# A change to a kernel

A Trainium2 kernel in raw Bass. Each change is traced through the code before it is run; then its result is given, and at the end why.

## The inputs

From the reference program:

~~~python
D_MODEL = 1024
BATCH = 1
SEQ = 1024
DEPTH = 2
GRID_W = 64
CTX_LEN = 256
RET_HEADS = 8
RET_DK = 64
RET_DV = 64
QK_WIDTH = RET_HEADS * RET_DK
RET_WIDTH = RET_HEADS * RET_DV
CONV_CH = 512
CONV_WIDTH = 31
MIX_WIDTH = RET_WIDTH + CONV_CH
D_FF = 4 * D_MODEL
CHUNK = 128
ROPE_BASE = 10000.0
LN_EPS = 1e-5
DEEPNORM_ALPHA = (2 * DEPTH) ** 0.25
DEEPNORM_BETA = (8 * DEPTH) ** -0.25
Q_OFF = 0
K_OFF = Q_OFF + QK_WIDTH
V_OFF = K_OFF + QK_WIDTH
G_OFF = V_OFF + RET_WIDTH
A_OFF = G_OFF + RET_WIDTH
B_OFF = A_OFF + CONV_CH
IN_WIDTH = B_OFF + CONV_CH
kernel_name = 'hybrid_retention_conformer_dit'
_drawn_inputs = setup_inputs
def setup_inputs(seed: int = 0) -> dict:
    key = jax.random.key(seed)
    ks = jax.random.split(key, 22)
    f32 = jnp.float32
    def nrm(k, shape, s):
        return jax.random.normal(k, shape, f32) * s
    base_rate = jnp.log(-jnp.log1p(-(2.0 ** (-5.0 - jnp.arange(RET_HEADS, dtype=f32)))))
    v_scale = jnp.ones((IN_WIDTH,), f32).at[V_OFF:G_OFF].set(DEEPNORM_BETA)
    return {
        'x': nrm(ks[0], (BATCH, SEQ, D_MODEL), 1.0),
        'c': nrm(ks[1], (BATCH, D_MODEL), 1.0),
        'ctx': nrm(ks[2], (BATCH, CTX_LEN, D_MODEL), 1.0),
        'c_ctx': nrm(ks[3], (D_MODEL,), 1.0),
        'w_ada': nrm(ks[4], (DEPTH, D_MODEL, 6 * D_MODEL), 0.5 * D_MODEL ** -0.5),
        'b_ada': nrm(ks[5], (DEPTH, 6 * D_MODEL), 0.01),
        'w_in': nrm(ks[6], (DEPTH, D_MODEL, IN_WIDTH), D_MODEL ** -0.5) * v_scale,
        'ret_log_rate_fwd': base_rate + nrm(ks[7], (DEPTH, RET_HEADS), 0.1),
        'ret_log_rate_bwd': base_rate + nrm(ks[8], (DEPTH, RET_HEADS), 0.1),
        'ret_gn_w': 1.0 + nrm(ks[9], (DEPTH, RET_WIDTH), 0.02),
        'ret_gn_b': nrm(ks[10], (DEPTH, RET_WIDTH), 0.02),
        'conv_w': nrm(ks[11], (DEPTH, CONV_WIDTH, CONV_CH), CONV_WIDTH ** -0.5),
        'conv_b': nrm(ks[12], (DEPTH, CONV_CH), 0.02),
        'conv_ln_w': 1.0 + nrm(ks[13], (DEPTH, CONV_CH), 0.02),
        'conv_ln_b': nrm(ks[14], (DEPTH, CONV_CH), 0.02),
        'w_out': nrm(ks[15], (DEPTH, MIX_WIDTH, D_MODEL), DEEPNORM_BETA * MIX_WIDTH ** -0.5),
        'ln1_w': 1.0 + nrm(ks[16], (DEPTH, D_MODEL), 0.02),
        'ln1_b': nrm(ks[17], (DEPTH, D_MODEL), 0.02),
        'w_ff1': nrm(ks[18], (DEPTH, D_MODEL, D_FF), D_MODEL ** -0.5),
        'w_ff2': nrm(ks[19], (DEPTH, D_FF, D_MODEL), DEEPNORM_BETA * D_FF ** -0.5),
        'ln2_w': 1.0 + nrm(ks[20], (DEPTH, D_MODEL), 0.02),
        'ln2_b': nrm(ks[21], (DEPTH, D_MODEL), 0.02),
    }
def setup_inputs(seed=0):
    import zlib
    import numpy as np
    out = dict(_drawn_inputs(seed))
    spreads = {}
    factors = {'b_ada': 6.312,
     'ret_log_rate_fwd': 22.648,
     'ret_log_rate_bwd': 22.712,
     'ret_gn_w': 41.925,
     'ret_gn_b': 41.938,
     'conv_b': 8.0,
     'conv_ln_w': 34.129,
     'conv_ln_b': 34.402}
    for name, (base, spread) in spreads.items():
        noise = np.random.default_rng([zlib.crc32(name.encode()), seed]).standard_normal(out[name].shape)
        drawn = base * np.exp(spread * noise) if base else spread * noise
        out[name] = jnp.asarray(drawn.astype(out[name].dtype))
    for name, factor in factors.items():
        out[name] = (out[name] * factor).astype(out[name].dtype)
    return out
~~~

## The kernel

This version passes the check below. Parts that the changes do not touch are left out, as marked.

~~~python
from contextlib import ExitStack
import numpy as np
import concourse.bass as bass
from concourse import mybir
from concourse.alu_op_type import AluOpType as ALU
F32 = mybir.dt.float32
F32R = mybir.dt.float32r
ACT = mybir.ActivationFunctionType
AX = mybir.AxisListType
P = 128
D = 1024
KT = D // P
DEPTH = 2
CTX_TILES, LAT_TILES = 2, 8
NT = CTX_TILES + LAT_TILES
# ... lines 16 to 25 left out
ALPHA = float((2 * DEPTH) ** 0.25)
# ... lines 27 to 34 left out
def tiles_of(layer):
    return list(range(0 if layer < DEPTH - 1 else CTX_TILES, NT))
def chunks_of(layer):
    lat = [(CTX_TILES, 4), (CTX_TILES + 4, 4)]
    return ([(0, CTX_TILES)] if layer < DEPTH - 1 else []) + lat
# ... lines 40 to 49 left out
def mix_in_plan(layer):
# ... lines 51 to 61 left out
        return max(n for n, st in enumerate(steps) if st[:2] == (kind, group[1]))
# ... lines 63 to 70 left out
    while n < len(steps) or posts or len(valued) < PAIRS * len(tiles) or pieces or finished or stored:
# ... lines 72 to 82 left out
        now = ready[:1] if ready and ready[0] in scored else []
# ... lines 84 to 119 left out
        room = 3 * width
# ... lines 121 to 162 left out
def layer_counts(l):
    n = len(tiles_of(l))
    runs = len(chunks_of(l))
    conv_steps, q_tiles, ret_steps = 4 * runs, PAIRS * NT, PAIRS * n
# ... lines 167 to 182 stand in the diff
        rot_part=4 * q_tiles, rot_done=2 * q_tiles,
        z_done=2 * n, z_read=2 * n)
# ... lines 185 to 195 left out
def build(nc, x, c, ctx, c_ctx, w_ada, b_ada, w_in, rate_f, rate_b, gn_w, gn_b, conv_w, conv_b,
          cln_w, cln_b, w_out, ln1_w, ln1_b, w_ff1, w_ff2, ln2_w, ln2_b, const_cols, const_rope, out):
    es = ExitStack()
    with es:
# ... lines 200 to 202 left out
        def sem(name):
            return es.enter_context(nc.semaphore(name))
# ... lines 205 to 208 left out
        x_d = nc.dram_tensor("residual_rows", (LAT_TILES * P, D), F32, kind="Internal").ap()
# ... lines 210 to 215 left out
        w_lo = sb("w_lo", [P, 4, UNIT], F32R)
# ... lines 217 to 223 stand in the diff
            state = [at]
# ... lines 225 to 235 left out
        keep = carver(0, KEEP)
        ident = keep(P)
        expo = keep(4)
        neg_half = keep(16)
# ... lines 240 to 247 left out
        modc = keep(4, 2, KT)
        bn = keep(2, 12)
        mv = keep(2, 2)
        rs = keep(2, 1)
        shift = keep(2, 1)
# ... lines 253 to 258 stand in the diff
        m = carver(XA, WORK)
# ... lines 260 to 288 left out
        ln1_rows = work[:, YA + P + 3 * D:YA + P + 5 * D].rearrange("p (a b) -> p a b", b=D)
# ... lines 290 to 294 left out
        ln2_rows = ada_whole
# ... lines 296 to 299 left out
        banks = [es.enter_context(nc.psum_tensor(f"bank{i}", [P, 512], F32)) for i in range(8)]
# ... lines 301 to 307 left out
        raw_in = [sem(f"raw_in{i}") for i in range(2)]
        w_high, w_ready, w_used = sem("w_high"), sem("w_ready"), sem("w_used")
        const_in, half_set = sem("const_in"), sem("half_set")
        cond_in, cond_ready = sem("cond_in"), sem("cond_ready")
        x_in = [sem(f"x_in{i}") for i in range(3)]
        ada_first_in = [sem(f"ada_first_in{i}") for i in range(8)]
        piece_in, bias_in = sem("piece_in"), sem("bias_in")
        ada_used, ada_row, ada_st, mod_turned = sem("ada_used"), sem("ada_row"), sem("ada_st"), sem("mod_turned")
        dve_chain, out_st, w_gated = sem("dve_chain"), sem("out_st"), sem("w_gated")
        x_st = sem("x_st")
        counts, pairs = layer_counts(0)
        S = {name: sem(name) for name in counts}
        S.update({name: [sem(f"{name}{i}") for i in range(2)] for name in pairs})
        def counted_before(l):
            base = {name: 0 for name in S}
            for before in range(l):
                for part in layer_counts(before):
                    for name, count in part.items():
                        base[name] += count
            return base
        BEFORE = [counted_before(l) for l in range(DEPTH)]
# ... lines 329 to 416 left out
        def split_low(pool, l, u):
            un = l * LAYER_UNITS + u
            pool.wait_ge(w_high, un + 1)
            s = slot_of(l, u)
            nc.gpsimd.tensor_tensor(slot(s, 1), raw[:, un % 2, :], slot(s, 0).bitcast(F32), ALU.subtract).then_inc(w_ready, 1)
# ... lines 422 to 425 left out
        def project(pe, l, u0, t, out_ps, first_tile, last_tile, done, part=slice(0, 512)):
# ... lines 427 to 443 left out
        N_IN0 = len(in_chunks(0, 0))
# ... lines 445 to 452 left out
        def last_block(l):
            chunks, T = chunks_of(l), tiles_of(l)
            seq = [("hidden", 0), ("hidden", 1)]
# ... lines 456 to 460 left out
        def by_vector(ln, j):
            return j % 2 == 1
        def beside_ln1(l):
            T, k, turns = tiles_of(l), 0, []
            items = in_chunks(l, 1)
# ... lines 466 to 472 stand in the diff
            return turns
# ... lines 474 to 481 left out
        def cond_of(t):
# ... lines 483 to 491 stand in the diff
            lat = 2 * REACH + CTX_TILES * P
            runs = [(CTX_TILES * P, 512, lat), (CTX_TILES * P + 512, 512, lat + 512)]
            return ([(0, CTX_TILES * P, 0)] if l < DEPTH - 1 else []) + runs
        def has_query(l, t):
            return t in tiles_of(l)
        def queries_before(l, q):
            return sum(has_query(l, i % NT) for i in range(q))
        def row_of(l, p, t):
            T = tiles_of(l)
# ... lines 501 to 503 left out
        def _(sp):
# ... lines 505 to 518 left out
                    sp.dma_start(ada_bias_rows(s, q), b_ada[l, j * D + q * 2 * P:j * D + (q + 1) * 2 * P].partition_broadcast(2)).then_inc(bias_in, 16)
            def modulation(l, which, done):
# ... lines 521 to 529 stand in the diff
                for i, r in enumerate((cln_w, cln_b)):
                    sp.dma_start(cln[:, i, :], r[l].rearrange("(k p) -> p k", p=P)).then_inc(S["conv_in"], 16)
                for ct in range(4):
                    sp.dma_start(cw[:, ct, :], conv_w[l, :, ct * P:(ct + 1) * P].rearrange("w p -> p w")).then_inc(S["conv_in"], 16)
# ... lines 534 to 539 left out
            sp.dma_start(X[:, 0:CTX_TILES, :], ctx.rearrange("a (t p) d -> p (a t) d", p=P)).then_inc(x_in[0], 16)
            for i, (t0, nt) in enumerate(chunks_of(DEPTH - 1)):
                rows_at = slice((t0 - CTX_TILES) * P, (t0 - CTX_TILES + nt) * P)
                sp.dma_start(X[:, t0:t0 + nt, :], x[0, rows_at, :].rearrange("(t p) d -> p t d", p=P)).then_inc(x_in[i + 1], 16)
            for l in range(DEPTH):
                s0, T = BEFORE[l], tiles_of(l)
                n = len(T)
                if l == 0:
# ... lines 548 to 554 stand in the diff
                if l:
                    sp.wait_ge(x_st, 32)
                sp.dma_start(dist, const_cols[:, P:3 * P].rearrange("p (a b) -> p a b", b=P)).then_inc(S["rope_in"], 16)
                sp.dma_start(rope, const_rope).then_inc(S["rope_in"], 16)
                if l == 0:
                    sp.wait_ge(mod_turned, ADA_FIRST)
                    ada_bias_load(ADA_FIRST)
                def rows_of(j):
                    t = T[j]
                    sp.dma_start(X[:, t, 0:512], o_d[l, t * P:(t + 1) * P, :]).then_inc(S["o_in"][j % 2], 16)
# ... lines 565 to 571 left out
                for a in plan:
                    if a[0] == "evac" and steps[a[1]][0] == "Q":
                        _, p, t = steps[a[1]]
# ... lines 575 to 578 left out
                    if a[0] == "values":
                        _, p, t, late = a
# ... lines 581 to 594 left out
                    if a[0] == "taps":
                        _, ct, a0, a1 = a
# ... lines 597 to 611 left out
                def residual(j):
                    t = T[j]
                    sp.wait_ge(S["mixtr_done"], s0["mixtr_done"] + j + 1)
                    if j >= 2:
                        sp.wait_ge(S["z_read"], s0["z_read"] + j - 1)
# ... lines 617 to 620 left out
                    else:
                        src = x[0, (t - CTX_TILES) * P:(t - CTX_TILES + 1) * P, :]
                    sp.dma_start(X[:, t, :], src).then_inc(S["res_in"][j % 2], 16)
                for i, r in enumerate((gn_w, gn_b)):
                    sp.dma_start(rows[:, i, :], r[l].partition_broadcast(P)).then_inc(S["rows_in"], 16)
# ... lines 626 to 631 stand in the diff
                    sp.wait_ge(S["mix_a"], s0["mix_a"] + j - 1)
                    gates_of(j)
                    residual(j - 2)
                residual(n - 2)
                residual(n - 1)
                for cd in range(2):
# ... lines 638 to 646 stand in the diff
                            sp.dma_start(ada_whole[:, i, :], w_ada[l + 1, (k + i) * P:(k + i + 1) * P, bass.ds(s * D, D)]).then_inc(piece_in, 32)
                    def ada_section(s, last):
# ... lines 649 to 675 left out
        def _(pe):
# ... lines 677 to 686 left out
            def transpose_step(l, which, j):
                s0, base = BEFORE[l], N_IN0 * which
                t0, n, k = in_chunks(l, which)[j]
# ... lines 690 to 697 left out
            for l in range(DEPTH):
# ... lines 699 to 702 left out
                def project_step(i):
# ... lines 704 to 710 left out
                    t0, nt = chunks_of(l)[t]
# ... lines 712 to 733 left out
                for a in plan:
# ... lines 735 to 759 left out
                    elif a[0] == "scores":
                        _, p, t, late = a
# ... lines 762 to 769 left out
                    elif a[0] == "values":
                        _, p, t, late = a
# ... lines 772 to 831 left out
                def hidden(b, ci, first, halves=(0, 1)):
                    t0, nt = chunks[ci]
# ... lines 834 to 900 left out
        def _(act):
# ... lines 902 to 915 left out
            def modulate_step(l, which, j):
                s0, base = BEFORE[l], N_IN0 * which
                t0, n, k = in_chunks(l, which)[j]
# ... lines 919 to 921 left out
                nc.scalar.activation(stream, stream, ACT.Identity,
                                     bias=modc[:, 2 * which, cd, k:k + 1], scale=modc[:, 2 * which + 1, cd, k:k + 1]).then_inc(S["mod_in"], 1)
            for l in range(DEPTH):
# ... lines 925 to 929 left out
                act.wait_ge(S["one_added"], s0["one_added"] + 1)
                for j in range(N_IN0):
                    if l == 0 and j in (KT, KT + 4):
                        load(l, 2 + (j > KT))
                    if l and j in (4, 12):
                        load(l, 2 + (j > 4))
                    modulate_step(l, 0, j)
                if l:
                    act.wait_ge(x_st, 32)
                act.wait_ge(S["split_in"], s0["split_in"] + N_IN0)
                steps, plan = PLANS[l]
                qn, bs, as_ = ([sum(st[0] == kind for st in steps[:i]) for i in range(len(steps) + 1)] for kind in "QBA")
                R = len(conv_ranges(l))
                act.wait_ge(S["zero_set"], s0["zero_set"] + 1)
                if l == 0:
                    ada_piece_load(ADA_FIRST, 0)
                for a in plan:
                    if a[0] == "load":
                        load(l, a[1])
                    elif a[0] == "ada_load":
                        _, s, k = a
# ... lines 951 to 957 stand in the diff
                        nc.scalar.activation(q_dec[:, :, 0], decay[:, 0, :], ACT.Exp, scale=expo[:, 0:1])
                        nc.scalar.activation(q_dec[:, :, 1], decay[:, 1, :], ACT.Exp, scale=expo[:, 1:2])
                        nc.scalar.activation(k_dec_raw[:, :, 0], decay[:, 0, :], ACT.Exp, scale=expo[:, 2:3])
                        nc.scalar.activation(k_dec_raw[:, :, 1], decay[:, 1, :], ACT.Exp, scale=expo[:, 3:4])
# ... lines 962 to 965 left out
                        act.wait_ge(S["mask_arg"], s0["mask_arg"] + 1)
                        nc.scalar.activation(masks, masks, ACT.Exp).then_inc(S["mask_exp"], 1)
                    elif a[0] == "evac":
# ... lines 969 to 979 left out
                        else:
# ... lines 981 to 983 left out
                            own = slice(0 if has_query(l, t) else P, 2 * P)
# ... lines 985 to 1008 left out
                    elif a[0] == "scores":
                        _, p, t, late = a
# ... lines 1011 to 1018 left out
                    elif a[0] == "values":
                        _, p, t, late = a
# ... lines 1021 to 1028 left out
                for st in range(n + 2):
# ... lines 1030 to 1034 left out
                    if j >= 0:
# ... lines 1036 to 1038 left out
                        for k in range(4):
                            turned = banks[1][:, k * P:(k + 1) * P]
# ... lines 1041 to 1053 left out
                    if 0 <= j < n:
                        act.wait_ge(S["cn_shift"], s0["cn_shift"] + j + 1)
                        nc.scalar.activation(X[:, T[j], 512:D], banks[4 + j % 2][:, :], ACT.Identity,
                                             bias=shift[:, j % 2, :], scale=rs[:, j % 2, :]).then_inc(S["cnorm"], 1)
# ... lines 1058 to 1062 left out
                load(l, IN_UNITS + OUT_UNITS + 1)
                act.wait_ge(S["one_added"], s0["one_added"] + 2)
# ... lines 1065 to 1070 stand in the diff
                HB, YB = 2 * len(chunks), 2 * n
                u0 = l * LAYER_UNITS + IN_UNITS + OUT_UNITS
                def hidden(b, j, first=False):
                    nt = chunks[j // 2][1]
# ... lines 1075 to 1077 left out
                    nc.scalar.activation(relu[:, j % 2, 0:nt * P], banks[j % 2][:, 0:nt * P], ACT.Relu).then_inc(S["relu_done"], 1)
# ... lines 1079 to 1093 left out
                for ci, (t0, nt) in enumerate(chunks):
                    if ci == 0:
                        load(l, IN_UNITS + OUT_UNITS + 2)
                    if ci == len(chunks) - 1:
                        for i in range(KT * ci, KT * (ci + 1)):
                            modulate_step(l, 1, i)
# ... lines 1100 to 1108 stand in the diff
                        hidden(b, j)
                    next_weights(b, [*rest_of(b + 1), mlp_unit_parts(l, b + 2, 0)])
                more = l + 1 < DEPTH
# ... lines 1112 to 1114 left out
                seq = last_block(l)
                for p in range(len(seq) + 1):
                    if p < len(seq) and seq[p][0] == "hidden":
                        hidden(NBLK - 1, seq[p][1])
                    if p and seq[p - 1][0] == "share":
                        normalise(l, "ln2", seq[p - 1][1])
                    if more and p - seq.index(("hidden", HB - 1)) in (0, 2):
# ... lines 1122 to 1127 stand in the diff
            pool.wait_ge(half_set, 1)
# ... lines 1129 to 1136 stand in the diff
                nc.gpsimd.memset(diag_both, 0.0).then_inc(S["zero_set"], 1)
                steps, plan = PLANS[l]
                q = 0
                for a in plan:
                    if a[0] == "load":
                        split_low(pool, l, a[1])
                    elif a[0] == "evac" and steps[a[1]][0] == "Q":
                        _, p, t = steps[a[1]]
                        if q == 0:
                            pool.wait_ge(S["rope_in"], s0["rope_in"] + 32)
                            pool.wait_ge(S["kdec_done"], s0["kdec_done"] + 1)
# ... lines 1148 to 1175 left out
                for st in range(n + 1):
                    j = st - 1
                    if j >= 0:
# ... lines 1179 to 1186 left out
                        pool.wait_ge(S["silu_g"], s0["silu_g"] + j + 1)
                        nc.gpsimd.tensor_tensor(o, o, g_in[:, j % 2, :], ALU.mult).then_inc(S["mix_a"], 1)
                    if st < n:
                        pool.wait_ge(S["cn_var"], s0["cn_var"] + st + 1)
                        if st >= 2:
                            pool.wait_ge(S["cnorm"], s0["cnorm"] + st - 1)
                        nc.gpsimd.tensor_tensor(rs[:, st % 2, :], mv[:, st % 2, 1:2], neg_half[:, 0:1], ALU.pow).then_inc(S["cn_pow"], 1)
                        pool.wait_ge(S["gn_var"], s0["gn_var"] + st + 1)
                        nc.gpsimd.tensor_tensor(gstat[:, st % 2, 2 * HEADS:], gstat[:, st % 2, HEADS:2 * HEADS], neg_half[:, 0:HEADS], ALU.pow).then_inc(S["gn_pow"], 1)
                    if st in (1, 2):
# ... lines 1197 to 1223 stand in the diff
                    nc.gpsimd.tensor_tensor(raw[:, un % 2, :], raw[:, un % 2, :], gate2[:, 0, :], ALU.mult).then_inc(w_gated, 1)
                if l:
                    pool.wait_ge(S["gate2_in"], s0["gate2_in"] + 32)
                for u in (2, 3):
# ... lines 1228 to 1233 stand in the diff
                        if l and sl >= 2:
                            gate_weights(b, un)
                        pool.wait_ge(w_high, b * 4 + (un + 1))
                        nc.gpsimd.tensor_tensor(slot(mlp_slot(l, sl), 1), raw[:, un % 2, :], slot(mlp_slot(l, sl), 0).bitcast(F32), ALU.subtract).then_inc(w_ready, 1)
# ... lines 1238 to 1244 stand in the diff
            def link(ins):
                chained[0] += 1
                ins.then_inc(dve_chain, 1)
                dve.wait_ge(dve_chain, chained[0])
# ... lines 1249 to 1257 left out
            def split_step(l, which, j):
                s0, base = BEFORE[l], N_IN0 * which
                t0, n, k = in_chunks(l, which)[j]
                cols = slice(t0 * P, (t0 + n) * P)
                m32 = tr_bank(which, j)[:, 0:n * P]
                dve.wait_ge(S["mod_in"], s0["mod_in"] + base + j + 1)
                nc.vector.tensor_copy(x_hi[:, k, cols], m32).then_inc(S["hi_in"], 1)
                dve.wait_ge(S["hi_in"], s0["hi_in"] + base + j + 1)
                nc.vector.tensor_tensor(x_lo[:, k, cols], m32, x_hi[:, k, cols].bitcast(F32), ALU.subtract).then_inc(S["split_in"], 1)
            def row_stats(par, t, done):
                for half in range(2):
                    nc.vector.bn_stats(bn[:, par, 6 * half:6 * half + 6], X[:, t, half * 512:(half + 1) * 512]).then_inc(dve_chain, 1)
                chained[0] += 2
                dve.wait_ge(dve_chain, chained[0])
                link(nc.vector.bn_aggr(mv[:, par, :], bn[:, par, :]))
                nc.vector.tensor_scalar(mv[:, par, 1:2], mv[:, par, 1:2], EPS, None, ALU.add).then_inc(done, 1)
# ... lines 1274 to 1279 stand in the diff
                    xt = X[:, tiles_of(l)[j], :]
                    nc.vector.tensor_tensor(xt, xt, ln_rows[:, 0, :], ALU.mult).then_inc(S[ln + "_x"], 1)
            for l in range(DEPTH):
                s0, T = BEFORE[l], tiles_of(l)
                n = len(T)
                for s in range(0 if l else ADA_FIRST):
                    dve.wait_ge(mod_turned, s + 1)
                    turned = banks[s][:, 0:2 * P].rearrange("p (b q r) -> p b q r", b=2, r=32)[:, :, :, 0:2].rearrange("p b q c -> p c q b")
                    columns = modc[:, s, :, :].rearrange("p c (q b) -> p c q b", b=2)
                    last = nc.vector.tensor_scalar(columns, turned, float(s), None, ALU.add)
                if l == 0:
                    last.then_inc(S["one_added"], 1)
# ... lines 1292 to 1298 stand in the diff
                link(nc.vector.memset(u_t[:, :, UT - REACH:UT], 0.0))
                steps, plan = PLANS[l]
                qn, bs, as_ = ([sum(st[0] == kind for st in steps[:i]) for i in range(len(steps) + 1)] for kind in "QBA")
# ... lines 1302 to 1305 left out
                for a in plan:
                    if a[0] == "evac" and steps[a[1]][0] == "A":
                        i = a[1]
                        _, ct, r = steps[i]
                        t0, nt = chunks_of(l)[r]
# ... lines 1311 to 1321 left out
                        nc.vector.tensor_scalar(k_dec, k_dec_raw, K_SCALE, None, ALU.mult).then_inc(S["kdec_done"], 1)
# ... lines 1323 to 1331 left out
                    elif a[0] == "scan":
                        p = a[1]
                        base = 2 * NT * p
# ... lines 1335 to 1344 left out
                    elif a[0] == "scores":
                        _, p, t, late = a
# ... lines 1347 to 1351 left out
                    elif a[0] == "values":
                        _, p, t, late = a
# ... lines 1354 to 1369 left out
                    elif a[0] == "taps":
                        _, ct, a0, a1 = a
# ... lines 1372 to 1402 left out
                    nc.vector.scalar_tensor_tensor(X[:, T[j], 0:512], X[:, T[j], 0:512], ALPHA, z, ALU.mult, ALU.add).then_inc(S["z_read"], 1)
                def centre(j):
                    par = j % 2
                    o, mean, _, _ = heads_of(j)
# ... lines 1407 to 1409 left out
                    nc.vector.tensor_tensor(o, o, mean.unsqueeze(2).to_broadcast([P, HEADS, DK]), ALU.subtract).then_inc(S["gn_cent"], 1)
# ... lines 1411 to 1413 left out
                    nc.vector.tensor_scalar(mv[:, par, 1:2], mv[:, par, 1:2], EPS, None, ALU.add).then_inc(S["cn_var"], 1)
# ... lines 1415 to 1421 left out
                def variance(j):
                    _, _, var, _ = heads_of(j)
                    dve.wait_ge(S["sq_done"], s0["sq_done"] + j + 1)
                    link(nc.vector.tensor_reduce(var, sq.rearrange("p (h e) -> p h e", h=HEADS), AX.X, ALU.add))
                    nc.vector.tensor_scalar(var, var, 1.0 / DK, EPS, ALU.mult, ALU.add).then_inc(S["gn_var"], 1)
                def scale_heads(j):
                    o, _, _, rstd = heads_of(j)
                    dve.wait_ge(S["cn_pow"], s0["cn_pow"] + j + 1)
                    nc.vector.scalar_tensor_tensor(shift[:, j % 2, :], mv[:, j % 2, 0:1], -1.0, rs[:, j % 2, :], ALU.mult, ALU.mult).then_inc(S["cn_shift"], 1)
                    dve.wait_ge(S["gn_pow"], s0["gn_pow"] + j + 1)
                    nc.vector.tensor_tensor(o, o, rstd.unsqueeze(2).to_broadcast([P, HEADS, DK]), ALU.mult).then_inc(S["gn_norm"], 1)
# ... lines 1433 to 1435 left out
                for st in range(1, n + 4):
# ... lines 1437 to 1443 left out
                        low_part(st - 2)
# ... lines 1445 to 1452 stand in the diff
                        z = banks[2 + st % 2][:, :]
                        link(nc.vector.tensor_tensor(z, z, g_in[:, cond_of(T[st]), :], ALU.mult))
                        nc.vector.scalar_tensor_tensor(X[:, T[st], 512:D], X[:, T[st], 512:D], ALPHA, z, ALU.mult, ALU.add).then_inc(S["z_read"], 1)
                        dve.wait_ge(S["z_read"], s0["z_read"] + n + st + 1)
# ... lines 1457 to 1464 stand in the diff
                HB, YB = 2 * len(chunks), 2 * n
                def hidden(b, j, first):
                    t0, nt = chunks[j // 2]
                    cols = slice(t0 * P, (t0 + nt) * P)
                    w = nt * P
                    a32 = relu[:, j % 2, 0:w]
                    dve.wait_ge(S["relu_done"], s0["relu_done"] + b * HB + (j + 1))
                    nc.vector.tensor_tensor(a32, a32, a32, ALU.mult).then_inc(S["h_sq"], 1)
# ... lines 1473 to 1478 left out
                def share(b, first, tiles=range(n)):
                    for ti in tiles:
                        t = T[ti]
# ... lines 1482 to 1488 stand in the diff
                            dve.wait_ge(S["y_done"], s0["y_done"] + b * YB + (yi + 1))
                            gated = share_bank(l, yi)[:, :]
                            if not l:
                                nc.vector.tensor_tensor(gated, gated, gate2[:, cond_of(t), hc], ALU.mult).then_inc(S["y_gated"], 1)
                                dve.wait_ge(S["y_gated"], s0["y_gated"] + b * YB + (yi + 1))
                            nc.vector.tensor_tensor(X[:, t, hc], X[:, t, hc], gated, ALU.add).then_inc(S["y_read"], 1)
# ... lines 1495 to 1501 left out
                if l == 0:
                    with dve.Fori(0, 6) as s:
# ... lines 1504 to 1510 left out
                        for q in range(4):
                            row = ada_bias_rows(ADA_FIRST, q)
                            last = nc.vector.tensor_tensor(row, ps_ada[32 * q:32 * q + 2, 0:2 * P], row, ALU.add)
                        last.then_inc(ada_row, 1)
                with dve.Fori(1 if l else 13, NBLK - 1) as b:
                    for j in range(HB):
                        hidden(b, j, False)
# ... lines 1518 to 1525 stand in the diff
                    if p < len(seq) and seq[p][0] == "hidden":
                        hidden(NBLK - 1, seq[p][1], False)
                    elif p < len(seq):
                        ti = seq[p][1]
                        share(NBLK - 1, False, [ti])
                        dve.wait_ge(S["y_read"], s0["y_read"] + (NBLK - 1) * YB + 2 * (ti + 1))
                        row_stats(ti % 2, T[ti], S["ln2_var"])
# ... lines 1533 to 1539 stand in the diff
def kernel(**inputs):
    import concourse.bacc as bacc
# ... lines 1542 to 1550 left out
~~~

## The check

Each version is built for the chip and then run in the instruction-level simulator with its race detector on. The run must end, and the outputs must be finite and agree with the reference within bounds. A version can fail by a data race, a semaphore race, a deadlock, NaN or inf, wrong values, a read of memory that it has not written, or a refusal by the build. The simulator fills memory that was never written with NaN and refuses most reads of bytes that still belong to an earlier tile.

## Change 1, to the kernel above

~~~diff
--- before.py
+++ after.py
@@ -167,16 +167,15 @@
     t_in, t_mlp = (1 + runs if l else runs) * KT, runs * KT
     hidden, shares = 2 * runs * NBLK, 2 * n * NBLK
     each = {
-        1: "kdec_done mask_arg mask_exp zero_set",
         2: "dec_op one_added",
-        n: "scaled cvt_done cnorm cn_var cn_pow conv_aff gn_cent gn_var gn_pow gn_norm mix_a mixtr_done "
-           "cn_shift mix_hi mix_lo silu_g sq_done ln_var ln_pow ln_shift ln_act ln1_done ln2_var ln2_pow ln2_shift "
-           "ln2_act ln2_done",
-        n // 2: "ln_x ln_own ln2_x ln2_own",
+        n: "cvt_done cnorm cn_var cn_pow conv_aff gn_cent gn_var gn_pow gn_norm mix_a mixtr_done "
+           "cn_shift mix_hi mix_lo silu_g sq_done ln_var ln_pow ln_shift ln_act ln1_own ln1_done ln2_var ln2_pow ln2_shift "
+           "ln2_act",
+        1: "kdec_done mask_arg mask_exp zero_set rows_scaled",
     }
     counts = {name: k for k, names in each.items() for name in names.split()}
     counts.update(
-        small_in=96 if l else 32, mod2_in=64, conv_in=112, rope_in=32, rows_in=64, gate_in=64, gate2_in=32, ln2_in=32, cv_st=64,
+        small_in=128 if l else 32, mod2_in=96, ln2_done=LAT_TILES, ln2_own=LAT_TILES // 2 if l else LAT_TILES, ln2_x=LAT_TILES // 2 if l else 0, conv_in=112, rope_in=32, rows_in=64, gate_in=64, gate2_in=32, ln2_in=32, cv_st=64,
         tr_in=t_in + t_mlp, hi_in=t_in + t_mlp, mod_in=t_in + t_mlp, split_in=t_in + t_mlp, gn_aff=2 * n,
         proj_done=2 * conv_steps + q_tiles, post_evac=ret_steps,
         sig_done=conv_steps, glu_done=conv_steps, conv_op=4 * TAPS * runs, scan_op=2 * NT * PAIRS,
@@ -217,7 +216,7 @@
         h_hi = sb("h_hi", [P, 2, NTOK], F32R)
         h_lo = sb("h_lo", [P, 2, NTOK], F32R)
         raw = sb("raw", [P, 2, UNIT])
-        KEEP, Y_SIZE = 664, 6400
+        KEEP, Y_SIZE = 664 + 4 * KT, 6400
         WORK = KEEP + NT * D + Y_SIZE
         work = sb("work", [P, WORK])
         def carver(at, limit):
@@ -253,6 +252,8 @@
         cond = keep(KT, 2)
         cond_s = keep(KT, 2)
         gstat = keep(2, 3 * HEADS)
+        ln_cols = keep(2, KT)
+        ln_moved = keep(2, KT)
         XA = KEEP
         YA = XA + NT * D
         X = work[:, XA:YA].rearrange("p (t d) -> p t d", d=D)
@@ -466,7 +467,7 @@
             for turn in range(len(T) + 2):
                 turns.append([])
                 room = 8 if turn <= len(T) else KT * CTX_TILES * 2
-                while k < len(items) - KT and T.index(items[k][0] + items[k][1] - 1) + 4 <= turn and sum(items[i][1] for i in turns[-1]) < room:
+                while k < len(items) - KT and T.index(items[k][0] + items[k][1] - 1) + 2 <= turn and sum(items[i][1] for i in turns[-1]) < room:
                     turns[-1].append(k)
                     k += 1
             assert k == len(items) - KT
@@ -483,9 +484,9 @@
             return 1 if t < CTX_TILES else 0
         def ln_source_ready(eng, l, which, t_last):
             if which:
-                eng.wait_ge(S["ln1_done"], BEFORE[l]["ln1_done"] + tiles_of(l).index(t_last) + 1)
+                eng.wait_ge(S["ln_act"], BEFORE[l]["ln_act"] + tiles_of(l).index(t_last) + 1)
             elif l:
-                eng.wait_ge(S["ln2_done"], BEFORE[l - 1]["ln2_done"] + tiles_of(l - 1).index(t_last) + 1)
+                eng.wait_ge(S["ln2_act"], BEFORE[l - 1]["ln2_act"] + tiles_of(l - 1).index(t_last) + 1)
             else:
                 eng.wait_ge(x_in[[CTX_TILES - 1, CTX_TILES + 3, NT - 1].index(t_last)], 16)
         def conv_ranges(l):
@@ -521,9 +522,14 @@
                 for i, sec in enumerate((0, 1, 3, 4)[2 * which:2 * which + 2]):
                     for cd in range(2):
                         sp.dma_start(modc[:, 2 * which + i, cd, :], ada_d[l, cd, sec * D:(sec + 1) * D].rearrange("(k p) -> p k", p=P)).then_inc(done, 16)
+            def norm_columns(w, b, done):
+                for i, r in enumerate((w, b)):
+                    sp.dma_start(ln_cols[:, i, :], r.rearrange("(k p) -> p k", p=P)).then_inc(done, 16)
             def small_loads(l):
                 if l:
                     modulation(l, 0, S["small_in"])
+                    sp.wait_ge(S["one_added"], BEFORE[l - 1]["one_added"] + 2)
+                    norm_columns(ln2_w[l - 1], ln2_b[l - 1], S["small_in"])
                 for d, rate in enumerate((rate_f, rate_b)):
                     sp.dma_start(decay[:, d, :], rate[l].partition_broadcast(P)).then_inc(S["small_in"], 16)
                 sp.dma_start(cb, conv_b[l].rearrange("(k p) -> p k", p=P)).then_inc(S["conv_in"], 16)
@@ -548,7 +554,7 @@
                     small_loads(l)
                 else:
                     for i, (t0, nt) in enumerate(chunks_of(DEPTH - 1)):
-                        ln_source_ready(sp, l, 0, t0 + nt - 1)
+                        sp.wait_ge(S["ln2_done"], BEFORE[l - 1]["ln2_done"] + t0 + nt - CTX_TILES)
                         rows_at = slice((t0 - CTX_TILES) * P, (t0 - CTX_TILES + nt) * P)
                         sp.dma_start(x_d[rows_at, :].rearrange("(t p) d -> p t d", p=P), X[:, t0:t0 + nt, :]).then_inc(x_st, 16)
                 sp.wait_ge(S["split_in"], s0["split_in"] + N_IN0)
@@ -626,6 +632,9 @@
                 for cd in range(2):
                     sp.dma_start(gate_row[:, cd, :], ada_d[l, cd, 2 * D:2 * D + 512].partition_broadcast(P)).then_inc(S["rows_in"], 16)
                 modulation(l, 1, S["mod2_in"])
+                if l:
+                    sp.wait_ge(S["one_added"], s0["one_added"] + 1)
+                norm_columns(ln1_w[l], ln1_b[l], S["mod2_in"])
                 for j in range(2, n):
                     sp.wait_ge(S["cvt_done"], s0["cvt_done"] + j - 1)
                     rows_of(j)
@@ -638,9 +647,10 @@
                     sp.dma_start(g_in[:, cd, :], ada_d[l, cd, 2 * D + 512:3 * D].partition_broadcast(P)).then_inc(S["gate_in"], 16)
                 for i, r in enumerate((ln1_w, ln1_b)):
                     sp.dma_start(ln1_rows[:, i, :], r[l].partition_broadcast(P)).then_inc(S["gate_in"], 16)
-                sp.wait_ge(S["ln1_done"], s0["ln1_done"] + n)
+                sp.wait_ge(S["z_read"], s0["z_read"] + 2 * n)
                 for cd in range(2):
                     sp.dma_start(gate2[:, cd, :], ada_d[l, cd, 5 * D:6 * D].partition_broadcast(P)).then_inc(S["gate2_in"], 16)
+                sp.wait_ge(S["ln1_done"], s0["ln1_done"] + n)
                 if l + 1 < DEPTH:
                     def ada_pair(s, k):
                         for i in range(2):
@@ -951,7 +961,7 @@
                         act.wait_ge(ada_used, KT * s + k)
                         ada_piece_load(s, k)
                     elif a[0] == "masks":
-                        act.wait_ge(S["small_in"], s0["small_in"] + (96 if l else 32))
+                        act.wait_ge(S["small_in"], s0["small_in"] + (128 if l else 32))
                         nc.scalar.activation(decay, decay, ACT.Exp).then_inc(S["dec_op"], 1)
                         act.wait_ge(S["dec_op"], s0["dec_op"] + 1)
                         act.wait_ge(const_in, 32)
@@ -1065,6 +1075,9 @@
                 for turn, steps_now in enumerate(beside_ln1(l)):
                     if 1 <= turn <= n:
                         normalise(l, "ln", turn - 1)
+                    if turn == 2:
+                        act.wait_ge(S["gate_in"], s0["gate_in"] + 64)
+                        nc.scalar.activation(ln1_rows, ln1_rows, ACT.Copy, scale=ALPHA).then_inc(S["rows_scaled"], 1)
                     for i in steps_now:
                         modulate_step(l, 1, i)
                 chunks = chunks_of(l)
@@ -1100,9 +1113,6 @@
                         load(l, IN_UNITS + OUT_UNITS + 3)
                     hidden(0, 2 * ci, True)
                     hidden(0, 2 * ci + 1, True)
-                    act.wait_ge(S["tr_in"], s0["tr_in"] + N_IN0 + KT * (ci + 1))
-                    for t in range(t0, t0 + nt):
-                        nc.scalar.activation(X[:, t, :], X[:, t, :], ACT.Copy, scale=ALPHA).then_inc(S["scaled"], 1)
                 next_weights(0, [*rest_of(1), mlp_unit_parts(l, 2, 0)])
                 with act.Fori(1, NBLK - 2) as b:
                     for j in range(HB):
@@ -1122,6 +1132,10 @@
                         load(l + 1, (p - seq.index(("hidden", HB - 1))) // 2)
         @block.gpsimd
         def _(pool):
+            def norm_rows(t, done_before, ln_rows, own, base, done):
+                nc.gpsimd.tensor_tensor(X[:, t, :], X[:, t, :], ln_rows[:, 0, :], ALU.mult).then_inc(own, 1)
+                pool.wait_ge(own, base + done_before + 1)
+                nc.gpsimd.tensor_tensor(X[:, t, :], X[:, t, :], ln_rows[:, 1, :], ALU.add).then_inc(done, 1)
             nc.gpsimd.memset(ada_b[0], 0.0)
             nc.gpsimd.memset(ada_b[1], 0.0)
             nc.gpsimd.memset(neg_half, -0.5).then_inc(half_set, 1)
@@ -1129,8 +1143,15 @@
             for l in range(DEPTH):
                 s0, T = BEFORE[l], tiles_of(l)
                 n = len(T)
-                for u in range(2 if l else 0, 4):
-                    split_low(pool, l, u)
+                if not l:
+                    for u in range(4):
+                        split_low(pool, l, u)
+                for ci in range(2 if l else 0):
+                    pool.wait_ge(S["tr_in"], s0["tr_in"] + KT * (ci + 1))
+                    for i in range(4):
+                        norm_rows(CTX_TILES + 4 * ci + i, 4 * ci + i, ln2_rows, S["ln2_own"], BEFORE[0]["ln2_own"], S["ln2_done"])
+                        if ci == 0 and i % 2:
+                            split_low(pool, l, 2 + i // 2)
                 pool.wait_ge(S["split_in"], s0["split_in"] + N_IN0)
                 if l:
                     pool.wait_ge(x_st, 32)
@@ -1197,27 +1218,26 @@
                         split_low(pool, l, IN_UNITS + 3 + st)
                 for u in range(6, 10):
                     split_low(pool, l, IN_UNITS + u)
-                def layer_norm_part(ln, done, ln_rows):
-                    for st in range(n + 2):
-                        if st < n:
-                            pool.wait_ge(S[ln + "_var"], s0[ln + "_var"] + st + 1)
-                            if st >= 2:
-                                pool.wait_ge(S[ln + "_act"], s0[ln + "_act"] + st - 1)
-                            nc.gpsimd.tensor_tensor(rs[:, st % 2, :], mv[:, st % 2, 1:2], neg_half[:, 0:1], ALU.pow).then_inc(S[ln + "_pow"], 1)
-                        if st >= 2:
-                            j = st - 2
-                            xt = X[:, T[j], :]
-                            if by_vector(ln, j):
-                                pool.wait_ge(S[ln + "_x"], s0[ln + "_x"] + sum(by_vector(ln, i) for i in range(j + 1)))
-                            else:
-                                pool.wait_ge(S[ln + "_act"], s0[ln + "_act"] + j + 1)
-                                nc.gpsimd.tensor_tensor(xt, xt, ln_rows[:, 0, :], ALU.mult).then_inc(S[ln + "_own"], 1)
-                                pool.wait_ge(S[ln + "_own"], s0[ln + "_own"] + j // 2 + 1)
-                            nc.gpsimd.tensor_tensor(xt, xt, ln_rows[:, 1, :], ALU.add).then_inc(done, 1)
-                        if ln == "ln2" and l + 1 < DEPTH and st in (5, 8):
-                            split_low(pool, l + 1, (st - 5) // 3)
-                pool.wait_ge(S["gate_in"], s0["gate_in"] + 64)
-                layer_norm_part("ln", S["ln1_done"], ln1_rows)
+                def norm_power(ln, st):
+                    pool.wait_ge(S[ln + "_var"], s0[ln + "_var"] + st + 1)
+                    if st >= 2:
+                        pool.wait_ge(S[ln + "_act"], s0[ln + "_act"] + st - 1)
+                    nc.gpsimd.tensor_tensor(rs[:, st % 2, :], mv[:, st % 2, 1:2], neg_half[:, 0:1], ALU.pow).then_inc(S[ln + "_pow"], 1)
+                def ln1_tile(j):
+                    ci = next(i for i, (t0, nt) in enumerate(chunks_of(l)) if t0 <= T[j] < t0 + nt)
+                    pool.wait_ge(S["tr_in"], s0["tr_in"] + N_IN0 + KT * (ci + 1))
+                    norm_rows(T[j], j, ln1_rows, S["ln1_own"], s0["ln1_own"], S["ln1_done"])
+                turns = beside_ln1(l)
+                turned = [max(t for t, now in enumerate(turns) if KT * ci + KT - 1 in now) for ci in range(len(chunks_of(l)) - 1)]
+                tiles_turned = [turned[ci] for ci, (_, nt) in enumerate(chunks_of(l)[:-1]) for _ in range(nt)]
+                taken = 0
+                for turn in range(n):
+                    norm_power("ln", turn)
+                    if turn == 3:
+                        pool.wait_ge(S["rows_scaled"], s0["rows_scaled"] + 1)
+                    if taken < len(tiles_turned) and tiles_turned[taken] < turn:
+                        ln1_tile(taken)
+                        taken += 1
                 u0 = l * LAYER_UNITS + IN_UNITS + OUT_UNITS
                 def gate_weights(b, un):
                     pool.wait_ge(raw_in[un % 2], b * 64 + 32 * (un // 2 + 1))
@@ -1228,6 +1248,8 @@
                     if l:
                         gate_weights(0, u0 + u)
                     split_low(pool, l, IN_UNITS + OUT_UNITS + u)
+                for j in range(taken, n):
+                    ln1_tile(j)
                 def mlp_block(b, units):
                     for sl in range(units):
                         un = u0 + 4 + sl
@@ -1238,7 +1260,22 @@
                 with pool.Fori(0, NBLK - 1) as b:
                     mlp_block(b, 4)
                 pool.wait_ge(S["ln2_in"], s0["ln2_in"] + 32)
-                layer_norm_part("ln2", S["ln2_done"], ln2_rows)
+                for st in range(n + 2):
+                    if st < n:
+                        norm_power("ln2", st)
+                    if l + 1 < DEPTH:
+                        if st in (5, 8):
+                            split_low(pool, l + 1, (st - 5) // 3)
+                    elif st >= 2:
+                        j = st - 2
+                        xt = X[:, T[j], :]
+                        if by_vector("ln2", j):
+                            pool.wait_ge(S["ln2_x"], s0["ln2_x"] + sum(by_vector("ln2", i) for i in range(j + 1)))
+                        else:
+                            pool.wait_ge(S["ln2_act"], s0["ln2_act"] + j + 1)
+                            nc.gpsimd.tensor_tensor(xt, xt, ln2_rows[:, 0, :], ALU.mult).then_inc(S["ln2_own"], 1)
+                            pool.wait_ge(S["ln2_own"], s0["ln2_own"] + j // 2 + 1)
+                        nc.gpsimd.tensor_tensor(xt, xt, ln2_rows[:, 1, :], ALU.add).then_inc(S["ln2_done"], 1)
         @block.vector
         def _(dve):
             chained = [0]
@@ -1274,6 +1311,13 @@
             def ln_shift(l, j, ln):
                 dve.wait_ge(S[ln + "_pow"], BEFORE[l][ln + "_pow"] + j + 1)
                 nc.vector.scalar_tensor_tensor(shift[:, j % 2, :], mv[:, j % 2, 0:1], -1.0, rs[:, j % 2, :], ALU.mult, ALU.mult).then_inc(S[ln + "_shift"], 1)
+            def fold_norm(which):
+                moved, scale = modc[:, 2 * which, :, :], modc[:, 2 * which + 1, :, :]
+                w, b = (ln_cols[:, i, :].unsqueeze(1).to_broadcast([P, 2, KT]) for i in range(2))
+                link(nc.vector.tensor_scalar(scale, scale, 1.0, None, ALU.add))
+                link(nc.vector.tensor_tensor(ln_moved, scale, b, ALU.mult))
+                link(nc.vector.tensor_tensor(moved, moved, ln_moved, ALU.add))
+                nc.vector.tensor_tensor(scale, scale, w, ALU.mult).then_inc(S["one_added"], 1)
             def ln_weight(l, j, ln, ln_rows):
                 if by_vector(ln, j):
                     dve.wait_ge(S[ln + "_act"], BEFORE[l][ln + "_act"] + j + 1)
@@ -1292,7 +1336,7 @@
                 for j in range(N_IN0):
                     split_step(l, 0, j)
                 if l:
-                    dve.wait_ge(x_st, 32)
+                    dve.wait_ge(x_st, 16)
                 nc.vector.memset(u_t[:, :, 0:REACH], 0.0)
                 mid = REACH + CTX_TILES * P
                 nc.vector.memset(u_t[:, :, mid:mid + 2 * REACH], 0.0)
@@ -1445,8 +1489,8 @@
                     if st < n:
                         variance(st)
                 dve.wait_ge(S["gate_in"], s0["gate_in"] + 64)
-                dve.wait_ge(S["mod2_in"], s0["mod2_in"] + 64)
-                nc.vector.tensor_scalar(modc[:, 3, :, :], modc[:, 3, :, :], 1.0, None, ALU.add).then_inc(S["one_added"], 1)
+                dve.wait_ge(S["mod2_in"], s0["mod2_in"] + 96)
+                fold_norm(1)
                 for st, steps_now in enumerate(beside_ln1(l)):
                     if st < n:
                         dve.wait_ge(S["z_done"], s0["z_done"] + n + st + 1)
@@ -1457,8 +1501,6 @@
                         row_stats(st % 2, T[st], S["ln_var"])
                     if 1 <= st <= n:
                         ln_shift(l, st - 1, "ln")
-                    if st >= 2:
-                        ln_weight(l, st - 2, "ln", ln1_rows)
                     for i in steps_now:
                         split_step(l, 1, i)
                 chunks = chunks_of(l)
@@ -1482,7 +1524,7 @@
                         if first:
                             if ti == 0:
                                 dve.wait_ge(S["gate2_in"], s0["gate2_in"] + 32)
-                            dve.wait_ge(S["scaled"], s0["scaled"] + ti + 1)
+                            dve.wait_ge(S["ln1_done"], s0["ln1_done"] + ti + 1)
                         for half in range(2):
                             yi = 2 * ti + half
                             hc = slice(half * 512, (half + 1) * 512)
@@ -1518,8 +1560,8 @@
                     share(b, False)
                 if l + 1 < DEPTH:
                     s1 = BEFORE[l + 1]
-                    dve.wait_ge(S["small_in"], s1["small_in"] + 96)
-                    nc.vector.tensor_scalar(modc[:, 1, :, :], modc[:, 1, :, :], 1.0, None, ALU.add).then_inc(S["one_added"], 1)
+                    dve.wait_ge(S["small_in"], s1["small_in"] + 128)
+                    fold_norm(0)
                 dve.wait_ge(S["ln2_in"], s0["ln2_in"] + 32)
                 seq = last_block(l)
                 for p in range(len(seq) + 2):
@@ -1533,7 +1575,8 @@
                     if 0 < p <= len(seq) and seq[p - 1][0] == "share":
                         ln_shift(l, seq[p - 1][1], "ln2")
                     if p > 1 and seq[p - 2][0] == "share":
-                        ln_weight(l, seq[p - 2][1], "ln2", ln2_rows)
+                        if l == DEPTH - 1:
+                            ln_weight(l, seq[p - 2][1], "ln2", ln2_rows)
 INPUTS = ["x", "c", "ctx", "c_ctx", "w_ada", "b_ada", "w_in", "ret_log_rate_fwd", "ret_log_rate_bwd",
           "ret_gn_w", "ret_gn_b", "conv_w", "conv_b", "conv_ln_w", "conv_ln_b", "w_out", "ln1_w", "ln1_b",
           "w_ff1", "w_ff2", "ln2_w", "ln2_b"]
~~~

### Trace

1. Hunks in order.
- Counts: `scaled`, `ln_x` and `ln_own` go, `ln1_own` and `rows_scaled` come; `small_in` 128, `mod2_in` 96, `ln2_done` 8, `ln2_own` 8 then 4, `ln2_x` 0 then 4.
- KEEP grows by 32 columns for `ln_cols` and `ln_moved`.
- `beside_ln1` offset 4 becomes 2.
- `ln_source_ready` waits on `ln_act`/`ln2_act`.
- SP: `norm_columns`, the residual stores gated by `ln2_done`, gate2 gated by `z_read`.
- ACT: the 128 wait, scaling of `ln1_rows`, removal of the X scaling.
- Pool: `norm_rows`, the deferred ln2 rows at layer 1, `norm_power`, `ln1_tile`, a new ln2 tail.
- DVE: `fold_norm`, `x_st` wait 32 becomes 16, `ln_weight` dropped for ln1 and for layer 0's ln2, `share` waits `ln1_done`.

2. Space and DMA counts. `keep(2, KT)` twice is 16+16 = 32 = 4*KT columns, 128 bytes per partition. `small_in` for l=1: modulation 4 DMAs, columns 2, decay 2, so 8*16 = 128. `mod2_in`: 4+2 = 6, so 96. Both match their waits.

3. Algebra. The normalised x is turned without w and b. `fold_norm` gives scale=(1+s), moved += (1+s)*b, then scale *= w. ACT computes scale*x+bias, so the modulation is unchanged. Each dependent DVE pair goes through `link`. The residual ALPHA*(x*w+b) equals x*(ALPHA*w)+ALPHA*b, and `ACT.Copy, scale=ALPHA` covers both rows. The values hold.

4. Can `ln_cols` be overwritten early? `one_added` in layer 0: 1 from the modulation columns, 2 from `fold_norm(1)`. `small_loads(1)` waits BEFORE[0]+2 = 2, so ln1's columns are read. `fold_norm(0)` gives 3, and in layer 1 `sp.wait_ge(S["one_added"], s0["one_added"] + 1)` is 3. The fourth and last increment is layer 1's `fold_norm(1)`, total 4 = 2 per layer. Closed.

5. `beside_ln1` by hand, l=0, n=10. Chunk 0 (tiles 0,1; width 2) starts at turn 3, four items a turn, ending at turn 4. Chunk 1 has last index 5, starts at turn 7 with two items a turn, ending at turn 10. The assertion holds. For l=1, n=8, chunk 0 runs turns 5 to 8. ACT normalises tile j at turn j+1, so `ln_act` for the last tile is raised one turn before its transposes. No wait reaches forward.

6. Pool beside ln1. `tiles_turned` is [4,4,10,10,10,10] for l=0, so `ln1_tile(0)` comes at turn 5 and `ln1_tile(1)` at turn 6. `rows_scaled` is awaited at turn 3, before both. ACT scales at turn 2 after `gate_in` 64, which DVE already required. `norm_rows` waits for `tr_in` of the chunk, so the transposes have read X. The multiply and add are linked by `ln1_own` (done_before+1). In l=1 `taken` stays 0. The remaining tiles follow MLP units 2 and 3. The last chunk's transposes need no later pool work in the printed lines. `share` waits `ln1_done` ti+1, which replaces `scaled`. No cycle shows.

7. Gate2: waiting for `ln1_done` would now be circular in layer 1, since the pool's `gate_weights` waits `gate2_in` before the remaining `ln1_tile`s. The move to `z_read` 2n removes that. Does gate2 overlay `ln1_rows`? Its address is left out, so this is not decided. The `ln1_done` wait still stands before the ada pieces.

8. Deferred ln2. In layer 1 the pool waits `tr_in` for KT*(ci+1), then norms four tiles. `ln2_own` runs 1..8 from base 0, matching count 8; layer 1 starts at 8 and uses 4. `ln2_done` reaches 4, then 8. SP waits t0+nt-CTX_TILES = 4 and 8. The multiplier rows are unscaled, as x_d should hold the plain residual. Layer 1's `ln2_x` base is 0 with 4 increments. `split_low` units 0,1 come in the layer 0 tail and 2,3 between tiles. Counts agree.

9. The x_st wait. SP issues store 1 (tiles 2-5) after `ln2_done` 4, `.then_inc(x_st, 16)`, and store 2 (tiles 6-9) after `ln2_done` 8, again `.then_inc(x_st, 16)`. Nothing between them waits for store 1 to complete. DVE now does `dve.wait_ge(x_st, 16)` before the memsets of `u_t`. Which increments meet 16? The wait at 32 needed both. At 16 it can be met by store 1, by store 2, or by a mix.

10. Does sharing the SP queue order them? The Trainium skill's DMA page says completion is not FIFO per issuing engine, and that two DMAs in flight sharing one semaphore can fill each other's count; it asks for one semaphore per in-flight slot. Does pool work between the stores order them? It delays issue of store 2 by four tile norms, but that is time, not a wait on `x_st`. The DVE's earlier `split_step` waits say nothing about the stores. The kernel elsewhere gives concurrent DMAs separate semaphores: `x_in[0..2]` and `o_in[j % 2]`. Nothing closes this.

11. What does it guard? The offset of `u_t` is left out. The wait suggests that its rows lie over X tiles read by store 1. If store 2's increments meet the wait, the memset could overwrite bytes that store 1 still reads, a data race behind the same fault. ACT, pool and SP still wait for 32, so only the DVE memsets are exposed.

12. Weighing. Algebra, counts, turns and the moved row norms trace clean. The unordered pair of stores behind a partial wait is present whenever both are in flight, and the detector should meet it at layer 1's start. The forecast is a semaphore race on `x_st`, with a data race on the memset bytes as the second reading.

Verdict before the run: it fails with a semaphore race (chance of passing: 14 in 100).

### Result

The version failed with a semaphore race.

~~~text
SemaphoreRace: SP (I-569) increments semaphore 129:x_st from 16 to 32 and is not ordered after DVE (I-17140)'s wait for it >= 16, which can be met by SP (I-567) (incremented it to 16) and also by this update: on hardware the wait may pass after either.
~~~

## Trying a fix

Steps 9 to 11 found it: I-567 and I-569 are the two residual stores, and I-17140 is the DVE's wait for 16. This repair counts both stores. Restoring 32 alone needs no left-out address.

~~~diff
--- before.py
+++ after.py
@@ -1337,5 +1337,5 @@
                     split_step(l, 0, j)
                 if l:
-                    dve.wait_ge(x_st, 16)
+                    dve.wait_ge(x_st, 32)
                 nc.vector.memset(u_t[:, :, 0:REACH], 0.0)
                 mid = REACH + CTX_TILES * P
~~~

Two stores of 16 total exactly 32, so no increment can stand in for another, and the memsets follow both reads. The pool's last row norms need transposes fed by split steps that the DVE has finished before this wait, so no cycle appears. No count or space changes. The remaining risk is a fault that this one hid, chiefly an overlay at a left-out address, such as ln2_rows in layer 1 or gate2. Chance of passing: 88 in 100.

The patched version passed the check.

The run confirms that a wait for both stores removes the reported race; the patched version was not run on a chip. It cures the fault but gives up the DVE's start beside the second store, and whether that store needed the wait rests on `u_t`'s left-out offset. The forecast's "transposes fed by split steps" is backwards: `split_step` waits for `mod_in`, raised after the transposes. The last row norms need only transposes that come before the DVE's last split steps, so they do not wait for the DVE's wait on `x_st`, and no cycle follows.

## Why change 1 failed

The deciding rule is that an increment which a partial wait did not count is safe when it is ordered after the wait, or after the increments that the wait counted. The message applies it, and the Trainium skill's DMA page on completion order gives the ground. Before the change, `dve.wait_ge(x_st, 32)` protected the memsets: 32 is the full total.

On a chip the wait could pass before the first store has finished. Whether the `u_t` memsets then spoil bytes still being stored depends on where `u_t` lies, which is left out.

The trace in hindsight. The forecast was right. Steps 9 and 10 decided it, and both hold. The recounts hold as well: 128 and 96 for the loads, `one_added` 1 to 4, `tiles_turned` [4,4,10,10,10,10]. Step 11's "so only the DVE memsets are exposed" rests on left-out lines, since later DVE writes follow the same wait, and `u_t` over X is a guess there. Step 6 places the `tr_in` wait in `norm_rows`; it stands in `ln1_tile`, before the call of `norm_rows`, so the order that the step draws from it is the same. Step 7 left gate2's placement open; the patched version keeps that move, so the check raised no objection to it. The data race on the memset bytes, named as the second reading, was not reported, and with the wait at 32 the patched version does not have it.

To carry over. When a wait on a semaphore shared by several DMAs is lowered from the full total to a partial one, check that every later increment is ordered after that wait or after the increments that it counts, or give each DMA in flight its own semaphore.
